# Overlapping the end of the input projection with the mixer-output loads, and splitting the residual reloads into smaller DMAs

A Trainium2 kernel in raw Bass, reviewed for correctness before it was run.

## The reference

~~~python
import jax, jax.numpy as jnp
from jax import lax
import numpy as np
D_MODEL = 2048
BATCH = 1
SEQ = 128
DEPTH = 1
DEC_BATCH = 1
DEC_SEQ = 512
PAST_LEN = 128
GRID_W = 64
MIX_WIDTH = D_MODEL
GLA_WIDTH = MIX_WIDTH // 2
POOL_WIDTH = MIX_WIDTH - GLA_WIDTH
GLA_HEADS = 4
GLA_DV = GLA_WIDTH // GLA_HEADS
GLA_DK = GLA_DV // 2
GLA_KEY_WIDTH = GLA_HEADS * GLA_DK
GLA_GATE_RANK = 16
GLA_GATE_TEMP = 16.0
GLA_CHUNK = 64
POOL_WINDOWS = (2, 4, 8, 16)
POOL_GROUPS = len(POOL_WINDOWS)
POOL_GROUP_DIM = POOL_WIDTH // POOL_GROUPS
D_FF = ((8 * D_MODEL + 2) // 3 + 255) // 256 * 256
ALPHA = (2 * DEPTH) ** 0.25
BETA = (8 * DEPTH) ** -0.25
LN_EPS = 1e-5
Q_OFF = 0
K_OFF = Q_OFF + GLA_KEY_WIDTH
V_OFF = K_OFF + GLA_KEY_WIDTH
G_OFF = V_OFF + GLA_WIDTH
AF_OFF = G_OFF + GLA_WIDTH
AB_OFF = AF_OFF + GLA_GATE_RANK
P_OFF = AB_OFF + GLA_GATE_RANK
IN_WIDTH = P_OFF + POOL_WIDTH
kernel_name = 'hymba_gla_pool_dit_step'
def layer_norm(x, g, b):
    xf = x.astype(jnp.float32)
    mu = jnp.mean(xf, axis=-1, keepdims=True)
    var = jnp.mean(jnp.square(xf - mu), axis=-1, keepdims=True)
    y = (xf - mu) * lax.rsqrt(var + LN_EPS) * g.astype(jnp.float32) + b.astype(jnp.float32)
    return y.astype(x.dtype)
def gla_chunked(q, k, v, log_a, s0):
    B, H, L, dk = q.shape
    dv = v.shape[-1]
    n = L // GLA_CHUNK
    r = lambda t: t.reshape(B, H, n, GLA_CHUNK, t.shape[-1])
    q, k, v, log_a = r(q), r(k), r(v), r(log_a)
    b = jnp.cumsum(log_a, axis=3)
    b_last = b[..., -1:, :]
    qe = q * jnp.exp(b)
    ke = k * jnp.exp(-b)
    kd = k * jnp.exp(b_last - b)
    order = jnp.tril(jnp.ones((GLA_CHUNK, GLA_CHUNK), dtype=bool))
    A = jnp.where(order, jnp.einsum('bhncd,bhnsd->bhncs', qe, ke), 0.0)
    o_intra = jnp.einsum('bhncs,bhnsv->bhncv', A, v)
    U = jnp.einsum('bhncd,bhncv->bhndv', kd, v)
    decay = jnp.exp(b_last[..., 0, :])
    def step(S, inp):
        d, u = inp
        return d[..., None] * S + u, S
    s_final, s_before = lax.scan(step, s0, (jnp.moveaxis(decay, 2, 0), jnp.moveaxis(U, 2, 0)))
    s_before = jnp.moveaxis(s_before, 0, 2)
    o = o_intra + jnp.einsum('bhncd,bhndv->bhncv', qe, s_before)
    return o.reshape(B, H, L, dv), s_final
def _window_bounds(n, w):
    idx = jnp.arange(n)
    lo = jnp.clip(idx - w // 2, 0, n)
    hi = jnp.clip(idx - w // 2 + w, 0, n)
    return lo, hi
def pool_1d(p, w):
    L = p.shape[1]
    P = jnp.concatenate([jnp.zeros_like(p[:, :1]), jnp.cumsum(p, axis=1)], axis=1)
    lo, hi = _window_bounds(L, w)
    cnt = (hi - lo).astype(p.dtype)
    return (P[:, hi] - P[:, lo]) / cnt[None, :, None] - p
def pool_2d(p, w):
    B, L, C = p.shape
    rows = L // GRID_W
    g = p.reshape(B, rows, GRID_W, C)
    P = jnp.pad(jnp.cumsum(jnp.cumsum(g, axis=1), axis=2), ((0, 0), (1, 0), (1, 0), (0, 0)))
    lr, hr = _window_bounds(rows, w)
    lc, hc = _window_bounds(GRID_W, w)
    Ph = P[:, hr]
    Pl = P[:, lr]
    s = Ph[:, :, hc] - Pl[:, :, hc] - Ph[:, :, lc] + Pl[:, :, lc]
    cnt = ((hr - lr)[:, None] * (hc - lc)[None, :]).astype(p.dtype)
    return (s / cnt[None, :, :, None] - g).reshape(B, L, C)
def mixer(h, s0_f, s0_b, on_grid, w_in, w_a2, b_a, gla_norm_g, w_pool, pool_scale, w_out):
    B, L, _ = h.shape
    f32 = jnp.float32
    z = h @ w_in
    q, k, v, g, a_f, a_b, p = jnp.split(z, [K_OFF, V_OFF, G_OFF, AF_OFF, AB_OFF, P_OFF], axis=-1)
    heads = lambda t, d: t.astype(f32).reshape(B, L, GLA_HEADS, d).transpose(0, 2, 1, 3)
    q = heads(q, GLA_DK) * (GLA_DK ** -0.5)
    k = heads(k, GLA_DK)
    v = heads(v, GLA_DV)
    log_a_f = heads(jax.nn.log_sigmoid((a_f @ w_a2[0] + b_a[0]).astype(f32)) / GLA_GATE_TEMP, GLA_DK)
    log_a_b = heads(jax.nn.log_sigmoid((a_b @ w_a2[1] + b_a[1]).astype(f32)) / GLA_GATE_TEMP, GLA_DK)
    flip = lambda t: jnp.flip(t, axis=2)
    o_f, s_f = gla_chunked(q, k, v, log_a_f, s0_f.astype(f32))
    o_b, s_b = gla_chunked(flip(q), flip(k), flip(v), flip(log_a_b), s0_b.astype(f32))
    o = (o_f + flip(o_b)).transpose(0, 2, 1, 3)
    o = o * lax.rsqrt(jnp.mean(jnp.square(o), axis=-1, keepdims=True) + LN_EPS)
    o = o * gla_norm_g.astype(f32).reshape(GLA_HEADS, GLA_DV)
    o = o.reshape(B, L, GLA_WIDTH) * jax.nn.silu(g.astype(f32))
    pf = p.astype(f32)
    pool_fn = pool_2d if on_grid else pool_1d
    pooled = jnp.stack([pool_fn(pf[..., i * POOL_GROUP_DIM:(i + 1) * POOL_GROUP_DIM], w)
                        for i, w in enumerate(POOL_WINDOWS)], axis=2)
    y_pool = jnp.einsum('blgc,gcd->blgd', pooled, w_pool).reshape(B, L, POOL_WIDTH)
    y_pool = y_pool * pool_scale.astype(f32)
    mixed = jnp.concatenate([o, y_pool], axis=-1).astype(h.dtype)
    return mixed @ w_out, s_f, s_b
def block(x, mod, s0_f, s0_b, on_grid, w_in, w_a2, b_a, gla_norm_g, w_pool, pool_scale, w_out,
          ln1_g, ln1_b, w_gu, w_down, ln2_g, ln2_b):
    sh1, sc1, g1, sh2, sc2, g2 = jnp.split(mod, 6, axis=-1)
    h = x * (1 + sc1) + sh1
    m, s_f, s_b = mixer(h, s0_f, s0_b, on_grid, w_in, w_a2, b_a, gla_norm_g, w_pool, pool_scale, w_out)
    x = layer_norm(ALPHA * x + g1 * m, ln1_g, ln1_b)
    h = x * (1 + sc2) + sh2
    gate, up = jnp.split(h @ w_gu, 2, axis=-1)
    f = (jax.nn.silu(gate) * up) @ w_down
    x = layer_norm(ALPHA * x + g2 * f, ln2_g, ln2_b)
    return x, s_f, s_b
def setup_inputs(seed: int = 0) -> dict:
    key = jax.random.key(seed)
    ks = jax.random.split(key, 22)
    nrm = lambda k, shape, s: jax.random.normal(k, shape, jnp.float32) * s
    return {
        'x_prompt': nrm(ks[0], (BATCH, SEQ, D_MODEL), 1.0),
        'x_sample': nrm(ks[1], (DEC_BATCH, DEC_SEQ, D_MODEL), 1.0),
        'state_gla': nrm(ks[2], (DEPTH, 2, DEC_BATCH, GLA_HEADS, GLA_DK, GLA_DV), 0.5),
        'c': nrm(ks[3], (DEC_BATCH, D_MODEL), 1.0),
        'c_ctx': nrm(ks[4], (D_MODEL,), 1.0),
        'ln_in_g': 1.0 + nrm(ks[5], (D_MODEL,), 0.05),
        'ln_in_b': nrm(ks[6], (D_MODEL,), 0.02),
        'w_ada': nrm(ks[7], (DEPTH, D_MODEL, 6 * D_MODEL), 0.5 * D_MODEL ** -0.5),
        'b_ada': nrm(ks[8], (DEPTH, 6 * D_MODEL), 0.02),
        'w_in': nrm(ks[9], (DEPTH, D_MODEL, IN_WIDTH), D_MODEL ** -0.5),
        'w_a2': nrm(ks[10], (DEPTH, 2, GLA_GATE_RANK, GLA_KEY_WIDTH), GLA_GATE_RANK ** -0.5),
        'b_a': nrm(ks[11], (DEPTH, 2, GLA_KEY_WIDTH), 0.5),
        'gla_norm_g': 1.0 + nrm(ks[12], (DEPTH, GLA_WIDTH), 0.05),
        'w_pool': nrm(ks[13], (DEPTH, POOL_GROUPS, POOL_GROUP_DIM, POOL_GROUP_DIM), POOL_GROUP_DIM ** -0.5),
        'pool_scale': 1.0 + nrm(ks[14], (DEPTH, POOL_WIDTH), 0.1),
        'w_out': nrm(ks[15], (DEPTH, MIX_WIDTH, D_MODEL), BETA * MIX_WIDTH ** -0.5),
        'ln1_g': 1.0 + nrm(ks[16], (DEPTH, D_MODEL), 0.05),
        'ln1_b': nrm(ks[17], (DEPTH, D_MODEL), 0.02),
        'w_gu': nrm(ks[18], (DEPTH, D_MODEL, 2 * D_FF), D_MODEL ** -0.5),
        'w_down': nrm(ks[19], (DEPTH, D_FF, D_MODEL), BETA * D_FF ** -0.5),
        'ln2_g': 1.0 + nrm(ks[20], (DEPTH, D_MODEL), 0.05),
        'ln2_b': nrm(ks[21], (DEPTH, D_MODEL), 0.02),
    }
def reference(x_prompt, x_sample, state_gla, c, c_ctx, ln_in_g, ln_in_b, w_ada, b_ada, w_in, w_a2,
              b_a, gla_norm_g, w_pool, pool_scale, w_out, ln1_g, ln1_b, w_gu, w_down, ln2_g, ln2_b):
    xp = layer_norm(x_prompt, ln_in_g, ln_in_b)
    xs = layer_norm(x_sample, ln_in_g, ln_in_b)
    zero_state = jnp.zeros((x_prompt.shape[0], GLA_HEADS, GLA_DK, GLA_DV), jnp.float32)
    states = []
    for l in range(DEPTH):
        lw = (w_in[l], w_a2[l], b_a[l], gla_norm_g[l], w_pool[l], pool_scale[l], w_out[l],
              ln1_g[l], ln1_b[l], w_gu[l], w_down[l], ln2_g[l], ln2_b[l])
        mod_ctx = jax.nn.silu(c_ctx) @ w_ada[l] + b_ada[l]
        mod_lat = (jax.nn.silu(c) @ w_ada[l] + b_ada[l])[:, None, :]
        xp, s_f, s_b = block(xp, mod_ctx, zero_state, zero_state, False, *lw)
        states.append(jnp.stack([s_f, s_b], axis=0))
        xs, _, _ = block(xs, mod_lat, state_gla[l, 0], state_gla[l, 1], True, *lw)
    y_prompt = xp
    y_sample = xs
    new_state_gla = jnp.stack(states, axis=0).astype(x_prompt.dtype)
    return (y_prompt, y_sample, new_state_gla)
_drawn_inputs = setup_inputs
def setup_inputs(seed=0):
    import zlib
    import numpy as np
    out = dict(_drawn_inputs(seed))
    spreads = {}
    factors = {'state_gla': 8.0,
     'gla_norm_g': 21.546,
     'pool_scale': 5.799,
     'ln1_b': 2.814,
     'ln2_b': 2.772}
    for name, (base, spread) in spreads.items():
        noise = np.random.default_rng([zlib.crc32(name.encode()), seed]).standard_normal(out[name].shape)
        drawn = base * np.exp(spread * noise) if base else spread * noise
        out[name] = __import__('jax').numpy.asarray(drawn.astype(out[name].dtype))
    for name, factor in factors.items():
        out[name] = (out[name] * factor).astype(out[name].dtype)
    return out
~~~

## The kernel before

This version passed the check below.

Parts that the change does not touch are left out, as marked.

~~~python
import numpy as np
import concourse.bass as bass
from concourse import mybir
F32 = mybir.dt.float32
F32R = mybir.dt.float32r
U32 = mybir.dt.uint32
ALU = mybir.AluOpType
ACT = mybir.ActivationFunctionType
P = 128
D = 2048
KT = D // P
N_PROMPT, N_SAMPLE = 128, 512
T = N_PROMPT + N_SAMPLE
TT = T // P
HALF = T // 2
GRID_W = 64
ROWS = N_SAMPLE // GRID_W
HEADS, DK, DV = 4, 128, 256
KEYW = HEADS * DK
RANK = 16
GATE_TEMP = 16.0
CHUNK = 64
NCH = T // CHUNK
P_CH = N_PROMPT // CHUNK
WINDOWS = (2, 4, 8, 16)
GROUPW = 256
D_FF = 5632
FB = D_FF // P
ALPHA = 2.0 ** 0.25
EPS = 1e-5
UNIT = 2048
N_IN = 33
N_OUT = 16
SC, SH = 0, 1
V_OFF, G_OFF, A_OFF, P_OFF = 1024, 2048, 3072, 3104
K_ARR = 2 * RANK + 1
# ... lines 37 to 49 left out
PLAN = unit_plan()
assert len(PLAN) == N_IN
KG_ORDER = (2, 3, 0, 1)
C_IDENT, C_TRI, C_ONES, C_IND = 0, 128, 384, 512
C_EPS = 516
C_VEC = 517
V_NORM, V_PSC, V_LNIN, V_LN1, V_BADA, V_COND = 0, 8, 16, 48, 80, 144
N_VEC = 176
C_MOD = C_VEC + N_VEC
C_FOLD = C_MOD + 64
C_STAT = C_FOLD + 64
C_MV = C_STAT + 48
C_BL = C_MV + 40
C_DEC = C_BL + NCH
C_SUM = C_DEC + NCH
C_COND = C_SUM + 2
N_PERM = C_COND + 32 * KT
L_Q, L_K, L_V, L_LA, L_E, L_E3 = 0, 640, 1280, 2560, 3200, 3840
L_QE, L_KE, L_ST, L_O, L_AT, L_WA = 4480, 5120, 5760, 8320, 9600, 10240
L_PA, L_PB, L_PC, L_POOLED, L_RC, L_WP, L_STAGE = 10496, 11280, 11920, 12560, 13840, 14480, 14992
PAD = 8
PROW = GRID_W + 2 * PAD
PPR = N_PROMPT + 2 * PAD
S_XT, S_X = 0, 10240
W_U, W_MIX = 0, 10240
W_GATE = (12800, 10240)
X_FIRST, S_TMP = 10240, 15360
D_RAW = 10240
DG = 4
N_DG = FB // DG
HK = KT // 2
VER = HK * HALF
QUAD = HK * P
B11, B21, B22, T2, T3, T4, T1 = range(7)
X_SLOT = {B21: 0, B22: 2, T2: 1, T3: 3}
SLOT_AFTER = (B21, T2, B22, T3)
N_PROD = 7 * FB
A11, A12, A21, A22, S1 = range(5)
W_OF = (A11, A12, A12, A11, A21, A22, S1)
TURN_A, TURN_B = (0, 6, 7, 5), (2, 3, 4)
LOW = 16384
PRO_ROW, PRO_TMP = 0, 1024
H_RING, H_ROW = 0, 2048
F_A, F_B, F_SIL, F_HF = 0, 640, 960, 1280
G_GATE, G_BIAS, G_LN = 0, 1024, 1536
HIGH = 2560
STEP = 2048
SECTIONS = ((1, SC), (0, SH))
FIRST_STEPS = 32
RING = 3
ADA = [(2, "row", 0), (4, "col", SC), (3, "col", SH), (5, "row", 1)]
X_AFTER = {0: 1, 1: 2, 3: 3, 5: 4}
TURN_AFTER = {0: 0, 1: 1, 3: 2, 4: 3, 6: 4}
N_ADA = 16
ADA_STEPS = 4 * N_ADA
ADA_FROM, ADA_TO = 8, 88
# ... lines 106 to 160 left out
FILLS = []
SCHEDULE = add_pairs(make_schedule(), FILLS)
USES = {(kind, a, b): uses for kind, a, b, uses in SCHEDULE}
# ... lines 164 to 171 left out
STAGE = stage_uses()
STAGE_AT = {key: i for i, key in enumerate(STAGE)}
def spills_before(i, slot):
    return sum(1 for k in range(i) if k % 2 == slot and STAGE[k][0] != "v")
def chunk_order(d):
# ... lines 177 to 185 left out
FINAL = 9
def backbone(nc, x_all, state_gla, w_ada, w_in_b, wa2, w_pool_l, w_out, w_gu_b, w_down, consts,
             vecs, rcnt, rows, y_all, new_state):
    xn_d = nc.dram_tensor("normed_scratch", (TT, P, D), F32, kind="Internal").ap()
    hid_d = nc.dram_tensor("hidden_scratch", (FB, P, T), F32, kind="Internal").ap()
    mix_d = nc.dram_tensor("mixed_scratch", (KT, P, T), F32, kind="Internal").ap()
    gs_d = nc.dram_tensor("silu_g_scratch", (8, P, T), F32, kind="Internal").ap()
    mod_d = nc.dram_tensor("gates_scratch", (2, 2, D), F32, kind="Internal").ap()
# ... lines 194 to 198 left out
    perm = nc.alloc_sbuf_tensor("perm", [P, N_PERM], F32)
    with nc.sbuf_tensor("x_raw", [P, 2 * KT * T], F32) as x_raw:
        pass
    first_ring = x_raw[:, KT * T:2 * KT * T]
    x_hi = nc.alloc_sbuf_tensor("x_hi", [P, KT, T], F32R)
    x_lo = nc.alloc_sbuf_tensor("x_lo", [P, KT, T], F32R)
    raw_w = nc.alloc_sbuf_tensor("raw_w", [P, 2, UNIT], F32)
    w_hi = nc.alloc_sbuf_tensor("w_hi", [P, 2, UNIT], F32R)
    w_lo = nc.alloc_sbuf_tensor("w_lo", [P, 2, UNIT], F32R)
    with nc.sbuf_tensor("low", [P, LOW], F32) as low:
        pass
    low_r = nc.alloc_sbuf_tensor("low_r", [P, LOW], F32R)
    high = nc.alloc_sbuf_tensor("high", [P, HIGH], F32)
    ps = nc.alloc_psum_tensor("ps", [P, 8, 512], F32)
    flat_ps = ps[:, :, :].rearrange("p b c -> p (b c)")
    def sem(name):
        return nc.alloc_semaphore(name)
# ... lines 216 to 247 left out
    FIRST_USES = [[i for i in range(FIRST_STEPS) if first_slot_of(i) == n] for n in range(7)]
# ... lines 249 to 254 left out
    raw_flat = raw_w[:, :, :].rearrange("p s c -> p (s c)")
    def version(v, part, k):
        if v == B11:
            at = X_FIRST + VER * part + HALF * k
# ... lines 259 to 262 left out
        return u_half[:, part, HK * (v - T4) + k]
    def whole(v, part):
        if v == B11:
            return low_r[:, X_FIRST + VER * part:X_FIRST + VER * part + VER]
        if v in X_SLOT:
            return x_flat[part][:, VER * X_SLOT[v]:VER * X_SLOT[v] + VER]
        return u_half[:, part, HK * (v - T4):HK * (v - T4) + HK]
    def raw_version(v, part=1):
        if v in X_SLOT:
            at = KT * T * part + VER * X_SLOT[v]
# ... lines 273 to 276 left out
    h11, h12, h21, h22 = high[:, 0:VER], raw_version(T2, 0), raw_version(T3, 0), raw_version(B22)
    def weight(part, n):
        s = (n + 2) % 4
        return w_slots[part][:, QUAD * s:QUAD * s + QUAD]
# ... lines 281 to 328 left out
    final_state = sem("final_state")
    state_out = sem("state_out")
    squared = sem("squared")
    rms_done = sem("rms_done")
    o_normed = sem("o_normed")
    o_out = sem("o_out")
    staged = sem("staged")
    spilled = [sem("spilled0"), sem("spilled1")]
    pads_zero = sem("pads_zero")
    pa_ready = sem("pa_ready")
    pooled = sem("pooled")
    pool_in = sem("pool_in")
    ada_in = [sem(f"ada_in{i}") for i in range(RING)]
    ada_used = sem("ada_used")
    ada_row = sem("ada_row")
    row_out = sem("row_out")
    mix_in = [sem("mix_in0"), sem("mix_in1")]
    mix_split = sem("mix_split")
    u_in = sem("u_in")
    res_gain = sem("res_gain")
    gate_in = [sem("gate_in0"), sem("gate_in1")]
    out_filled = sem("out_filled")
    out_evac = sem("out_evac")
    ln1_moments = sem("ln1_moments")
    ln1_rstd = sem("ln1_rstd")
    scaled = sem("scaled")
    ln1_scale = sem("ln1_scale")
    ln1_normed = sem("ln1_normed")
    xn_out = sem("xn_out")
    turned2 = sem("turned2")
    h11_ready = sem("h11_ready")
# ... lines 360 to 398 left out
    OUT_ACC = TT * 4
    FU = N_IN + N_OUT
# ... lines 401 to 407 left out
    def _(sp):
        sp.dma_start(perm[:, 0:C_VEC], consts).then_inc(consts_in, 16)
        sp.dma_start(vec(0, N_VEC), vecs).then_inc(consts_in, 16)
        def load_x(t):
            if t >= 3:
                sp.wait_ge(turned, 4 * (t - 2))
            sp.dma_start(lo(S_X + (t % 3) * D, D), x_t[t]).then_inc(x_in[t % 3], 16)
        def load_first(i):
            n = first_slot_of(i)
# ... lines 417 to 421 left out
            group, part = SECTIONS[i // 4 % 2][0], i // 8
            sp.dma_start(first_slot(n), w_ada_v[group, part, i % 4]).then_inc(first_in[n], 16)
        def load_unit(u, src):
            if u >= 2:
# ... lines 426 to 440 left out
        load_unit(2, w_in_b[2])
        sp.wait_ge(h_split, KT)
        for i in range(RING):
            load_ada(i)
        for kind, a, b, uses in SCHEDULE:
# ... lines 446 to 454 left out
            elif kind == "row_store":
                x, k = USES["adasum", a, 0][0]
                sp.wait_ge(drained[x], k + 1)
                sp.dma_start(mod_d[ADA[a // 4][2], :, (a % 4) * 512:(a % 4) * 512 + 512],
                             high[0:2, H_ROW:H_ROW + 512]).then_inc(row_out, 16)
            elif kind == "wa":
                if a:
# ... lines 462 to 470 left out
            elif kind == "final":
                sp.wait_ge(final_state, g + 1)
                sp.dma_start(new_state[b, a], lo(L_ST + FINAL * 256, 256)).then_inc(state_out, 16)
            elif kind == "o_store":
                sp.wait_ge(o_normed, 2 * a + 2)
                sp.dma_start(mix_d[2 * a:2 * a + 2].rearrange("j p c -> p j c"),
                             lo(L_O, 2 * T).rearrange("p (j c) -> p j c", j=2)).then_inc(o_out, 16)
            elif kind == "main" and b == 3 and PLAN[a][0] == "p" and PLAN[a][2] == 0:
                g = PLAN[a][1]
                if g:
                    for x, k in USES["poolmm", g - 1, 0]:
                        sp.wait_ge(filled[x], k + 1)
                else:
                    sp.wait_ge(ada_used, ADA_STEPS)
                sp.dma_start(lo(L_RC, T), rcnt[g:g + 1, :].to_broadcast([P, T])).then_inc(pool_in, 16)
                sp.dma_start(lo(L_WP, 512).rearrange("p (c d) -> p c d", c=2),
                             w_pool_l[g]).then_inc(pool_in, 16)
        def load_mix(i):
            kt = KG_ORDER[i // 4] * 4 + i % 4
            base = W_MIX + (i % 2) * 2 * T
            if i >= 2:
                sp.wait_ge(mix_split, i - 1)
            sp.dma_start(lo(base, T), mix_d[kt]).then_inc(mix_in[i % 2], 16)
            if kt < 8:
                sp.dma_start(lo(base + T, T), gs_d[kt]).then_inc(mix_in[i % 2], 16)
        def load_gates(nb):
            base = W_GATE[nb % 2]
            if nb >= 2:
                sp.wait_ge(out_evac, TT * (nb - 1))
            c = slice(nb * 512, nb * 512 + 512)
            for i in range(2):
                sp.dma_start(lo(base + 512 * i, 512),
                             mod_d[0, i:i + 1, c].to_broadcast([P, 512])).then_inc(gate_in[nb % 2], 16)
            for i, row in enumerate((6, 0, 1)):
                sp.dma_start(lo(base + 1024 + 512 * i, 512),
                             rows[row:row + 1, c].to_broadcast([P, 512])).then_inc(gate_in[nb % 2], 16)
        n_out = spills_before(len(STAGE), 0), spills_before(len(STAGE), 1)
        sp.wait_ge(pooled, 8)
        for x, k in USES["poolmm", 3, 0]:
            sp.wait_ge(filled[x], k + 1)
        for x in range(2):
            sp.wait_ge(spilled[x], 16 * n_out[x])
        sp.wait_ge(o_out, 16 * HEADS)
        sp.wait_ge(row_out, 16 * 8)
        sp.wait_ge(state_out, 16 * 2 * HEADS)
        load_mix(0)
        load_mix(1)
        for x in range(2):
            sp.wait_ge(drained[x], FILLS[x])
        sp.dma_start(u_acc, x_all.rearrange("(t p) c -> p t c", p=P)).then_inc(u_in, 16)
        load_gates(0)
        for i in range(2, N_OUT):
            for m in range(4 * i - 6, min(4 * i - 2, KT)):
                load_mix(m)
            load_unit(N_IN + i, w_out_v[i // 4, KG_ORDER[i % 4]])
            if i == 5:
                sp.wait_ge(mix_split, KT)
            if i in (5, 7, 11):
                load_gates((i + 1) // 4 if i > 5 else 1)
        def load_quad(b, q):
            unit, half = 2 * b + q // 2, q % 2
            if b:
                sp.wait_ge(prod_split, 7 * (b - 1) + (4, 3, 5, 6)[q])
            else:
                sp.wait_ge(split_done, FU - 1 if q >= A21 else FU)
            sp.dma_start(quad(q), w_gu_b[unit, :, QUAD * half:QUAD * half + QUAD]).then_inc(quad_in[q], 16)
        for q in (A21, A22, A11, A12):
            load_quad(0, q)
        for t in range(TT):
            sp.wait_ge(ln1_normed, t + 1)
            sp.dma_start(xn_d[t], u_acc[:, t, :]).then_inc(xn_out, 16)
        def load_hid(j):
            if j < 2:
                sp.wait_ge(prod_done, N_PROD - 7 + B11 + 1)
            else:
                sp.wait_ge(hid_split, j - 1)
            if j < N_DG:
                for x in range(2):
                    sp.wait_ge(hid_out[x], 16 * (j + 1) * DG // 2)
            sp.dma_start(hid_raw(j), hid_d[DG * (j % N_DG):DG * (j % N_DG) + DG].rearrange(
                "k p c -> p k c")).then_inc(hid_in[j % 2], 16)
        def load_down(j):
            if j < 2:
                sp.wait_ge(prod_split, N_PROD - 7 + (4 if j == 0 else 6))
            else:
                sp.wait_ge(split_done, FU + j - 1)
            sp.dma_start(raw_w[:, j % 2, :], w_down_v[j // N_DG, j % N_DG]).then_inc(down_in[j % 2], 16)
        def store_hid(b):
            sp.wait_ge(gated, 2 * b + 2)
            sp.dma_start(hid_d[b], high[:, F_HF + T * (b % 2):F_HF + T * (b % 2) + T]).then_inc(hid_out[b % 2], 16)
        def load_down_rows(nb):
            if nb == 0:
                for x in range(2):
                    sp.wait_ge(hid_out[x], 16 * FB // 2)
            else:
                sp.wait_ge(down_evac, TT * nb)
            c = slice(nb * 512, nb * 512 + 512)
            for i in range(2):
                sp.dma_start(high[:, G_GATE + 512 * i:G_GATE + 512 * i + 512],
                             mod_d[1, i:i + 1, c].to_broadcast([P, 512])).then_inc(down_gates_in, 16)
            sp.dma_start(high[:, G_BIAS:G_BIAS + 512],
                         rows[7:8, c].to_broadcast([P, 512])).then_inc(down_gates_in, 16)
            for i in range(2):
                sp.dma_start(high[:, G_LN + 512 * i:G_LN + 512 * i + 512],
                             rows[2 + i:3 + i, c].to_broadcast([P, 512])).then_inc(down_gates_in, 16)
        for b in range(1, FB):
            load_quad(b, A12)
            load_quad(b, A11)
            if b >= 2:
                store_hid(b - 2)
            load_quad(b, A21)
            load_quad(b, A22)
        load_down(0)
        load_hid(0)
        load_down(1)
        load_hid(1)
        for b in range(FB - 2, FB):
            store_hid(b)
        load_down_rows(0)
        sp.wait_ge(prod_done, N_PROD)
        sp.wait_ge(xn_out, 16 * TT)
        sp.dma_start(u_acc, xn_d.rearrange("t p c -> p t c")).then_inc(xn_in, 16)
        for j in range(4 * N_DG):
            if j + 2 < 4 * N_DG:
                load_hid(j + 2)
                load_down(j + 2)
            if j % N_DG == 2 and j // N_DG:
                load_down_rows(j // N_DG)
        for i in range(2):
            sp.wait_ge(split_done, FU + 4 * N_DG - 1 + i)
            sp.dma_start(raw_w[:, i, :], rows[4 + i:5 + i, :].to_broadcast([P, D])).then_inc(tail_rows_in, 16)
        for t in range(TT):
            sp.wait_ge(y_done, t + 1)
            sp.dma_start(y_t[t], u_acc[:, t, :]).then_inc(y_out, 16)
        sp.wait_ge(y_out, 16 * TT)
    @block.gpsimd
    def _(pool):
        nc.gpsimd.memset(cols(C_COND, 32 * KT), 0.0).then_inc(cond_zero, 1)
        pool.wait_ge(h_split, KT)
        nc.gpsimd.memset(low[2 * RANK:K_ARR, L_AT:L_AT + T], 1.0).then_inc(ones_row, 1)
        pool.wait_ge(ada_used, ADA_STEPS)
        nc.gpsimd.memset(lo(L_PA, PPR + ROWS * PROW), 0.0).then_inc(pads_zero, 1)
        for b in range(FB):
            pool.wait_ge(quad_in[A21], 16 * (b + 1))
            pool.wait_ge(quad_in[A22], 16 * (b + 1))
            if b:
                pool.wait_ge(prod_split, 7 * b)
            else:
                pool.wait_ge(mix_split, KT)
            nc.gpsimd.tensor_tensor(quad(S1), quad(A21), quad(A22), ALU.add).then_inc(s1_formed, 1)
            pool.wait_ge(quad_in[A11], 16 * (b + 1))
# ... lines 622 to 635 left out
    def _(act):
        steps = [0]
        def link(ins):
            steps[0] += 1
            ins.then_inc(act_step, 1)
            act.wait_ge(act_step, steps[0])
        def split_in(u):
            s = u % 2
            act.wait_ge(raw_in[s], 16 * (u // 2 + 1))
            if u >= 2:
                act.wait_ge(unit_used, u - 1)
            nc.scalar.activation(w_hi[:, s, :], raw_w[:, s, :], ACT.Copy).then_inc(w_hi_done, 1)
        act.wait_ge(consts_in, 32)
# ... lines 649 to 692 left out
        def stage_free(i):
# ... lines 694 to 699 left out
            else:
                act.wait_ge(spilled[i % 2], 16 * spills_before(i - 1, i % 2))
        def evac(n):
            kind, h, j, _ = PLAN[n]
            act.wait_ge(unit_used, n + 1)
            if n == 0:
                act.wait_ge(h_split, KT)
            if kind == "a":
                for half in range(2):
# ... lines 709 to 726 left out
            elif kind == "g":
# ... lines 728 to 732 left out
                act.wait_ge(zin_evac, n + 1)
                act.dma_start(gs_d[2 * h + j], stage_slot(i)).then_inc(spilled[i % 2], 16)
            else:
                act.wait_ge(pads_zero, 1)
# ... lines 737 to 748 left out
        for kind, a, b, uses in SCHEDULE:
# ... lines 750 to 753 left out
            elif kind == "vT":
# ... lines 755 to 759 left out
                nc.scalar.activation(tiles(lo(L_V, TT * DV), DV)[:, :, b * P:(b + 1) * P],
                                     tiles(pair(x)), ACT.Copy).then_inc(drained[x], 1)
            elif kind == "gate":
                x, k = uses[0]
                e = lo(L_E, T)
                act.wait_ge(gate_split, g + 1)
                nc.scalar.activation(e, pair(x), ACT.Abs).then_inc(drained[x], 1)
                act.wait_ge(drained[x], k + 1)
                link(nc.scalar.activation(e, e, ACT.Exp, scale=-1.0))
                nc.scalar.activation(e, e, ACT.Ln, bias=1.0).then_inc(softplus, 1)
            elif kind == "cum":
# ... lines 771 to 776 left out
                nc.scalar.activation(lo(L_E, T), pair(x), ACT.Exp,
                                     scale=-1.0).then_inc(drained[x], 1)
            elif kind == "score":
                x, k = uses[1]
                act.wait_ge(filled[x], k + 1)
                nc.scalar.activation(lo(L_LA, T), pair(x), ACT.Copy).then_inc(drained[x], 1)
            elif kind == "square":
                for x, k in USES["mix", a, 1]:
                    act.wait_ge(drained[x], k + 1)
                nc.scalar.activation(lo(L_E, 2 * T), lo(L_O, 2 * T), ACT.Square).then_inc(squared, 1)
            elif kind == "norm":
                x, k = uses[0]
                act.wait_ge(filled[x], k + 1)
                nc.scalar.activation(lo(L_LA, T), pair(x), ACT.Ln, scale=1.0 / DV,
                                     bias=cols(C_EPS, 1)).then_inc(drained[x], 1)
                act.wait_ge(drained[x], k + 1)
                nc.scalar.activation(lo(L_LA, T), lo(L_LA, T), ACT.Exp, scale=-0.5).then_inc(rms_done, 1)
            elif kind == "poolmm":
                for blk, (x, k) in enumerate(uses):
# ... lines 796 to 798 left out
                    nc.scalar.activation(stage_slot(i), pair(x), ACT.Copy,
                                         scale=vec(V_PSC + 2 * a + blk, 1)).then_inc(drained[x], 1)
                    act.wait_ge(drained[x], k + 1)
                    act.dma_start(mix_d[8 + 2 * a + blk], stage_slot(i)).then_inc(spilled[i % 2], 16)
            elif kind == "adarow":
                act.wait_ge(ada_used, 4 * a + 4)
                rows_out = sum(1 for i in range(a) if ADA[i // 4][1] == "row")
                if a and ADA[(a - 1) // 4][1] == "row":
                    act.wait_ge(row_out, 16 * rows_out)
                elif a:
                    xx, kk = USES["adacol", a - 1, 0][0]
                    act.wait_ge(filled[xx], kk + 1)
                nc.scalar.activation(high[:, H_ROW:H_ROW + 512], ps[:, 3, :], ACT.Copy).then_inc(ada_row, 1)
            elif kind == "adasum":
                x, k = uses[0]
                act.wait_ge(filled[x], k + 1)
                nc.scalar.activation(high[0:2, H_ROW:H_ROW + 512], pair(x, 512)[0:2, :],
                                     ACT.Copy).then_inc(drained[x], 1)
        act.wait_ge(u_in, 16)
        for t in range(TT):
            nc.scalar.activation(u_acc[:, t, :], u_acc[:, t, :], ACT.Identity, bias=mv(TT + t, 3),
                                 scale=mv(TT + t, 2)).then_inc(x_normed, 1)
        for u in range(N_IN + 2, FU):
            split_in(u)
        def prod_round(n):
            b, i = divmod(n, 7)
            if n < 4:
                act.wait_ge(unit_used, FU - 1 if n < 2 else FU)
            else:
                act.wait_ge(prod_done, n - 3)
            if i < 2:
                act.wait_ge(quad_in[i], 16 * (b + 1))
            elif i == 2:
                act.wait_ge(s4_formed, b + 1)
            elif i == 3:
# ... lines 834 to 866 left out
        act.wait_ge(folded, 5)
        act.wait_ge(unit_used, FU)
        for k in range(HK):
            fold_low(k, 0, h21, h21_ready)
# ... lines 871 to 891 left out
        def hid_round(j):
            act.wait_ge(hid_in[j % 2], 16 * (j // 2 + 1))
            if j < 4:
                act.wait_ge(prod_done, N_PROD - 7 + SLOT_AFTER[j] + 1)
            else:
                act.wait_ge(down_used, j - 3)
            nc.scalar.activation(hid_slot(x_hi, j), hid_raw(j), ACT.Copy).then_inc(hid_hi, 1)
        def down_round(j):
            act.wait_ge(down_in[j % 2], 16 * (j // 2 + 1))
            if j < 2:
                act.wait_ge(prod_done, N_PROD - 2 + 2 * j)
            else:
                act.wait_ge(down_used, j - 1)
            nc.scalar.activation(w_hi[:, (j + 1) % 2, :], raw_w[:, j % 2, :], ACT.Copy).then_inc(down_hi, 1)
        for n in range(N_PROD):
            b, i = divmod(n, 7)
            if i == 1:
                act.wait_ge(prod_done, n)
                if b == 0:
                    act.wait_ge(t_formed, 1)
# ... lines 912 to 934 left out
    def _(dve):
        steps = [0]
        def link(ins):
            steps[0] += 1
            ins.then_inc(dve_step, 1)
            dve.wait_ge(dve_step, steps[0])
        def split_rest(u):
            s = u % 2
            dve.wait_ge(w_hi_done, u + 1)
# ... lines 944 to 1051 left out
        for kind, a, b, uses in SCHEDULE:
# ... lines 1053 to 1073 left out
            elif kind == "cum":
# ... lines 1075 to 1085 left out
                nc.vector.tensor_tensor(lo(L_E3, T), lo(L_K, T), lo(L_E3, T), ALU.mult).then_inc(kd_done, 1)
                dve.wait_ge(drained[x], k + 1)
                nc.vector.tensor_tensor(lo(L_KE, T), lo(L_K, T), lo(L_E, T), ALU.mult).then_inc(ke_done, 1)
            elif kind == "score":
# ... lines 1090 to 1093 left out
                mask = tri(b).bitcast(U32).unsqueeze(1).to_broadcast([P, TT, P])
                nc.vector.copy_predicated(tiles(lo(L_E3, T)), mask, tiles(pair(xa))).then_inc(drained[xa], 1)
            elif kind == "outer":
                pr, sa = chunk_order(b)
# ... lines 1098 to 1100 left out
                if g:
                    dve.wait_ge(state_out, 16 * g)
                dve.wait_ge(state_in, 16 * (g + 1))
                for i, c in enumerate(order):
# ... lines 1105 to 1118 left out
                    elif i % 4 == 3 or i == len(order) - 1:
                        ins.then_inc(drained[x], 1)
                        dve.wait_ge(drained[x], k + 1)
                    else:
                        link(ins)
            elif kind == "mix":
                for dv, (x, k) in enumerate(uses):
                    o = lo(L_O + dv * T, T)
                    dve.wait_ge(filled[x], k + 1)
                    if b == 0:
                        if a:
                            dve.wait_ge(o_out, 16 * a)
                        nc.vector.tensor_copy(o, pair(x)).then_inc(drained[x], 1)
                    else:
                        xx, kk = USES["mix", a, 0][dv]
                        dve.wait_ge(drained[xx], kk + 1)
                        nc.vector.tensor_tensor(o, o, pair(x), ALU.add).then_inc(drained[x], 1)
            elif kind == "norm":
                dve.wait_ge(rms_done, a + 1)
                for dv in range(2):
                    o = lo(L_O + dv * T, T)
                    nc.vector.scalar_tensor_tensor(o, o, vec(V_NORM + 2 * a + dv, 1), lo(L_LA, T),
                                                   ALU.mult, ALU.mult).then_inc(o_normed, 1)
                heads_normed += 1
            elif kind == "pool":
                n = [i for i, p in enumerate(PLAN) if p[:3] == ("p", a, b)][0]
                dve.wait_ge(zin_evac, n + 1)
                pool_tile(a, b)
        n_in = [0, 0]
        split_rest(N_IN + 1)
        dve.wait_ge(unit_used, N_IN)
        for i in range(KT):
            kt = KG_ORDER[i // 4] * 4 + i % 4
            base = W_MIX + (i % 2) * 2 * T
            n_in[i % 2] += 32 if kt < 8 else 16
            dve.wait_ge(mix_in[i % 2], n_in[i % 2])
            if kt < 8:
                link(nc.vector.tensor_tensor(lo(base, T), lo(base, T), lo(base + T, T), ALU.mult))
            split_tile(lo(base, T), kt, mix_split)
            if i in (7, 11):
                split_rest(N_IN + 2 + (i - 7) // 4)
        def prod_rest(n):
            dve.wait_ge(prod_hi, n + 1)
            nc.vector.tensor_tensor(weight(1, n), quad(W_OF[n % 7]), weight(0, n).bitcast(F32),
                                    ALU.subtract).then_inc(prod_split, 1)
        xa, ka = USES["adacol", 11, 0][0]
        dve.wait_ge(drained[xa], ka + 1)
        fold_norm(V_LN1, 0, KT)
        stat1 = cols(C_COND, 24 * TT).rearrange("p (t c) -> p t c", t=TT)
        for nb in range(4):
            base = W_GATE[nb % 2]
            dve.wait_ge(gate_in[nb % 2], 80 * (nb // 2 + 1))
            for i in range(2):
# ... lines 1172 to 1188 left out
            for t in range(TT):
# ... lines 1190 to 1195 left out
                else:
                    dve.wait_ge(unit_used, N_IN + 4 * nb + 4)
                link(nc.vector.tensor_tensor(acc, acc, gate, ALU.mult))
                nc.vector.scalar_tensor_tensor(blk, blk, ALPHA, acc, ALU.mult, ALU.add).then_inc(out_evac, 1)
# ... lines 1200 to 1228 left out
        for c in range(2):
            part = slice(c * VER // 2, (c + 1) * VER // 2)
            version_rest(whole(B11, 1)[:, part], h11[:, part], whole(B11, 0)[:, part], c + 1)
        dve.wait_ge(unit_used, FU)
        for k in range(HK):
            fold_high(k, 1, h12, h12_ready)
        dve.wait_ge(h12_ready, HK)
        dve.wait_ge(turned2, 4 * HK)
        dve.wait_ge(xn_out, 16 * TT)
        difference(raw_version(T1), by_token(h12), by_token(h11))
        version_rest(whole(B21, 1), h21, whole(B21, 0), 3)
# ... lines 1240 to 1264 left out
        def post(m):
# ... lines 1266 to 1271 left out
            if i == 2:
                return
            dve.wait_ge(prod_done, m + 1)
            if i == 1:
                dve.wait_ge(first_copy, b + 1)
# ... lines 1277 to 1312 left out
        for nb in range(4):
            at = G_GATE
            for g in range(N_DG):
                j = N_DG * nb + g
                if j + 2 < 4 * N_DG:
                    hid_rest(j + 2)
                if g == 6:
                    dve.wait_ge(down_gates_in, 80 * (nb + 1))
                    for i in range(2):
                        row = high[:, at + 512 * i:at + 512 * i + 512]
                        nc.vector.tensor_tensor(row, row, high[:, G_BIAS:G_BIAS + 512],
                                                ALU.add).then_inc(down_gates, 1)
                    dve.wait_ge(down_gates, 2 * nb + 2)
                    dve.wait_ge(xn_in, 16)
                    for t in range(TT):
                        blk = u_acc[:, t, nb * 512:nb * 512 + 512]
                        nc.vector.tensor_tensor(blk, blk, high[:, G_LN:G_LN + 512],
                                                ALU.mult).then_inc(ln1_gained, 1)
                    for t in range(TT):
                        blk = u_acc[:, t, nb * 512:nb * 512 + 512]
                        dve.wait_ge(ln1_gained, TT * nb + t + 1)
                        ins = nc.vector.tensor_tensor(blk, blk, high[:, G_LN + 512:G_LN + 1024], ALU.add)
                    link(ins)
            for t in range(TT):
                i = TT * nb + t
                gate = high[:, at + (0 if t == 0 else 512):at + (0 if t == 0 else 512) + 512]
                blk = u_acc[:, t, nb * 512:nb * 512 + 512]
                acc = ps[:, (i + 5) % 8, :]
                if t < TT - 1:
                    dve.wait_ge(down_filled, (TT - 1) * nb + t + 1)
                else:
                    dve.wait_ge(down_used, N_DG * (nb + 1))
                link(nc.vector.tensor_tensor(acc, acc, gate, ALU.mult))
                nc.vector.scalar_tensor_tensor(blk, blk, ALPHA, acc, ALU.mult, ALU.add).then_inc(down_evac, 1)
# ... lines 1347 to 1363 left out
    def _(pe):
# ... lines 1365 to 1371 left out
                    pe.wait_ge(turned_out, 4 * t + b - 1)
                for k in range(4):
                    c = (4 * b + k) * P
                    ins = nc.tensor.transpose(ps[:, 4 + b % 2, k * P:(k + 1) * P],
                                              lo(S_X + (t % 3) * D + c, P), ident)
                ins.then_inc(turned, 1)
        def ada_step(bank, tile, m, done):
            for j in range(4):
                ins = mm(ps[32 * j:32 * j + 32, bank, :], cond_pad[:, 4 * m + j, :], tile[:, j, :],
                         start=m == 0, stop=m == 3)
            ins.then_inc(done, 1)
        def main_part(n, b):
            for half in range(2):
                for k in range(4 * b, 4 * b + 4):
                    wh = w_hi[:, n % 2, k * P:(k + 1) * P]
                    wl = w_lo[:, n % 2, k * P:(k + 1) * P]
                    out = ps[:, main_bank(n, half), 0:HALF]
                    xh = x_hi[:, k, half * HALF:(half + 1) * HALF]
                    xl = x_lo[:, k, half * HALF:(half + 1) * HALF]
                    if n < 2 and half == 0:
                        pe.wait_ge(h_split, k + 1)
                    if n >= 2 and k == 0:
                        i = 2 * (n - 2) + half
                        pe.wait_ge(zin_evac, 1 if i < 2 else 2 if i == 2 else 3 + (i - 3) // 2)
                    mm(out, wh, xh, start=k == 0, stop=False)
                    mm(out, wh, xl, start=False, stop=False)
                    ins = mm(out, wl, xh, start=False, stop=k == KT - 1)
            if b == 3:
                ins.then_inc(unit_used, 1)
        def first_cols(i):
            pe.wait_ge(mod_rows, i + 1)
            pe.wait_ge(sums_ready, 1)
            if i < 2:
                pe.wait_ge(turned_out, 4 * TT)
            else:
                pe.wait_ge(mod_cols, i - 1)
            for k in range(4):
                c = PRO_ROW + 512 * (i % 2) + k * P
                ins = mm(ps[:, 4 + i % 2, 2 * k:2 * k + 2], high[:, c:c + P], group_sum,
                         start=True, stop=True)
            ins.then_inc(mod_turned, 1)
        used = [0] * 7
# ... lines 1414 to 1443 left out
        def take(x, k):
            if k:
                pe.wait_ge(drained[x], k)
        for kind, a, b, uses in SCHEDULE:
            g = scan_index(a, b) if kind in ("gate", "cum", "score", "outer", "mix") else 0
# ... lines 1449 to 1499 left out
            elif kind == "outer":
                xs, ks = USES["score", a, b][1]
                pe.wait_ge(drained[xs], ks + 1)
                for xv, kv in (USES["vT", a, 0][0], USES["vT", a, 1][0]):
                    pe.wait_ge(drained[xv], kv + 1)
                pr, sa = chunk_order(b)
                order = pr + sa[:-1]
# ... lines 1507 to 1516 left out
            elif kind == "mix":
                slots = state_slot(b)
                xs, ks = USES["score", a, b][0]
                pe.wait_ge(drained[xs], ks + 1)
                for xo, ko in USES["outer", a, b]:
                    pe.wait_ge(drained[xo], ko + 1)
                for dv, (x, k) in enumerate(uses):
                    take(x, k)
# ... lines 1525 to 1557 left out
            elif kind == "adacol":
# ... lines 1559 to 1564 left out
                ins.then_inc(filled[x], 1)
        pe.wait_ge(zin_evac, N_IN)
        for x in range(2):
            pe.wait_ge(drained[x], FILLS[x])
        for nb in range(4):
            for kg in range(4):
# ... lines 1571 to 1573 left out
                for t in range(TT):
# ... lines 1575 to 1591 left out
                    elif t == TT - 1:
                        ins.then_inc(unit_used, 1)
        def turn_half(bank, kt, half):
            out = ps[:, bank, 0:HALF]
            c = kt * P
# ... lines 1597 to 1643 left out
        for n in range(N_PROD):
# ... lines 1645 to 1647 left out
            for k in range(HK):
# ... lines 1649 to 1656 left out
                ins = mm(prod_bank(n), wl, version(v, 0, k), start=False, stop=k == HK - 1)
            ins.then_inc(prod_done, 1)
        for nb in range(4):
            for g in range(N_DG):
                j = N_DG * nb + g
                s = (j + 1) % 2
                pe.wait_ge(split_done, FU + j + 1)
                pe.wait_ge(hid_split, j + 1)
                if j == 0:
                    pe.wait_ge(posted, 4 * FB - 3)
                if j == N_DG:
                    pe.wait_ge(posted, 4 * FB)
                for t in range(TT):
                    i = TT * nb + t
# ... lines 1671 to 1705 left out
def kernel(x_prompt, x_sample, state_gla, c, c_ctx, ln_in_g, ln_in_b, w_ada, b_ada, w_in, w_a2, b_a,
# ... lines 1707 to 1746 left out
    args = {n: nc.dram_tensor(n, a.shape, F32, kind="ExternalInput").ap() for n, a in arrays.items()}
    args["y_all"] = nc.dram_tensor("y_all", (T, D), F32, kind="ExternalOutput").ap()
    args["new_state"] = nc.dram_tensor("new_state", (2, HEADS, DK, DV), F32, kind="ExternalOutput").ap()
# ... lines 1750 to 1754 left out
~~~

## The change

The change removes stalls at two phase boundaries. The last input unit runs its K groups in `KG_ORDER` and signals each group, so that the vector engine can overwrite those `x_hi`/`x_lo` tiles early. Each mixed tile is loaded as soon as its own spill or head store has landed. The residual `x` comes in per token tile, with weight splits moved ahead of its normalisation, and the LN1 result is reloaded one 512-column block at a time in the down projection.

~~~diff
--- before.py
+++ after.py
@@ -337,8 +337,9 @@
     pads_zero = sem("pads_zero")
     pa_ready = sem("pa_ready")
     pooled = sem("pooled")
     pool_in = sem("pool_in")
+    last_part = sem("last_part")
     ada_in = [sem(f"ada_in{i}") for i in range(RING)]
     ada_used = sem("ada_used")
     ada_row = sem("ada_row")
     row_out = sem("row_out")
@@ -489,8 +490,13 @@
             kt = KG_ORDER[i // 4] * 4 + i % 4
             base = W_MIX + (i % 2) * 2 * T
             if i >= 2:
                 sp.wait_ge(mix_split, i - 1)
+            key = ("g", kt // 2, kt % 2) if kt < 8 else ("y", kt // 2 - 4, kt % 2)
+            at = STAGE_AT[key]
+            sp.wait_ge(spilled[at % 2], 16 * spills_before(at + 1, at % 2))
+            if kt < 8:
+                sp.wait_ge(o_out, 16 * (kt // 2 + 1))
             sp.dma_start(lo(base, T), mix_d[kt]).then_inc(mix_in[i % 2], 16)
             if kt < 8:
                 sp.dma_start(lo(base + T, T), gs_d[kt]).then_inc(mix_in[i % 2], 16)
         def load_gates(nb):
@@ -507,23 +513,26 @@
         n_out = spills_before(len(STAGE), 0), spills_before(len(STAGE), 1)
         sp.wait_ge(pooled, 8)
         for x, k in USES["poolmm", 3, 0]:
             sp.wait_ge(filled[x], k + 1)
-        for x in range(2):
-            sp.wait_ge(spilled[x], 16 * n_out[x])
-        sp.wait_ge(o_out, 16 * HEADS)
-        sp.wait_ge(row_out, 16 * 8)
-        sp.wait_ge(state_out, 16 * 2 * HEADS)
         load_mix(0)
         load_mix(1)
-        for x in range(2):
-            sp.wait_ge(drained[x], FILLS[x])
-        sp.dma_start(u_acc, x_all.rearrange("(t p) c -> p t c", p=P)).then_inc(u_in, 16)
-        load_gates(0)
         for i in range(2, N_OUT):
             for m in range(4 * i - 6, min(4 * i - 2, KT)):
                 load_mix(m)
             load_unit(N_IN + i, w_out_v[i // 4, KG_ORDER[i % 4]])
+            if i == 3:
+                for x in range(2):
+                    sp.wait_ge(spilled[x], 16 * n_out[x])
+                    sp.wait_ge(drained[x], FILLS[x])
+                sp.wait_ge(o_out, 16 * HEADS)
+                sp.wait_ge(row_out, 16 * 8)
+                sp.wait_ge(state_out, 16 * 2 * HEADS)
+            if i in (3, 4):
+                for t in range(2 * i - 6, 3 * i - 7):
+                    sp.dma_start(u_acc[:, t, :], x_t[t]).then_inc(u_in, 16)
+            if i == 4:
+                load_gates(0)
             if i == 5:
                 sp.wait_ge(mix_split, KT)
             if i in (5, 7, 11):
                 load_gates((i + 1) // 4 if i > 5 else 1)
@@ -561,11 +570,14 @@
         def load_down_rows(nb):
             if nb == 0:
                 for x in range(2):
                     sp.wait_ge(hid_out[x], 16 * FB // 2)
+                sp.wait_ge(prod_done, N_PROD)
+                sp.wait_ge(xn_out, 16 * TT)
             else:
                 sp.wait_ge(down_evac, TT * nb)
             c = slice(nb * 512, nb * 512 + 512)
+            sp.dma_start(u_acc[:, :, c], xn_d.rearrange("t p c -> p t c")[:, :, c]).then_inc(xn_in, 16)
             for i in range(2):
                 sp.dma_start(high[:, G_GATE + 512 * i:G_GATE + 512 * i + 512],
                              mod_d[1, i:i + 1, c].to_broadcast([P, 512])).then_inc(down_gates_in, 16)
             sp.dma_start(high[:, G_BIAS:G_BIAS + 512],
@@ -583,19 +595,16 @@
         load_down(0)
         load_hid(0)
         load_down(1)
         load_hid(1)
-        for b in range(FB - 2, FB):
-            store_hid(b)
-        load_down_rows(0)
-        sp.wait_ge(prod_done, N_PROD)
-        sp.wait_ge(xn_out, 16 * TT)
-        sp.dma_start(u_acc, xn_d.rearrange("t p c -> p t c")).then_inc(xn_in, 16)
+        store_hid(FB - 2)
         for j in range(4 * N_DG):
             if j + 2 < 4 * N_DG:
                 load_hid(j + 2)
                 load_down(j + 2)
-            if j % N_DG == 2 and j // N_DG:
+            if j == 0:
+                store_hid(FB - 1)
+            if j % N_DG == 2:
                 load_down_rows(j // N_DG)
         for i in range(2):
             sp.wait_ge(split_done, FU + 4 * N_DG - 1 + i)
             sp.dma_start(raw_w[:, i, :], rows[4 + i:5 + i, :].to_broadcast([P, D])).then_inc(tail_rows_in, 16)
@@ -813,13 +822,15 @@
                 x, k = uses[0]
                 act.wait_ge(filled[x], k + 1)
                 nc.scalar.activation(high[0:2, H_ROW:H_ROW + 512], pair(x, 512)[0:2, :],
                                      ACT.Copy).then_inc(drained[x], 1)
-        act.wait_ge(u_in, 16)
+        split_in(N_IN + 2)
+        split_in(N_IN + 3)
         for t in range(TT):
+            act.wait_ge(u_in, 16 * (t + 1))
             nc.scalar.activation(u_acc[:, t, :], u_acc[:, t, :], ACT.Identity, bias=mv(TT + t, 3),
                                  scale=mv(TT + t, 2)).then_inc(x_normed, 1)
-        for u in range(N_IN + 2, FU):
+        for u in range(N_IN + 4, FU):
             split_in(u)
         def prod_round(n):
             b, i = divmod(n, 7)
             if n < 4:
@@ -1144,20 +1155,22 @@
                 n = [i for i, p in enumerate(PLAN) if p[:3] == ("p", a, b)][0]
                 dve.wait_ge(zin_evac, n + 1)
                 pool_tile(a, b)
         n_in = [0, 0]
-        split_rest(N_IN + 1)
-        dve.wait_ge(unit_used, N_IN)
         for i in range(KT):
             kt = KG_ORDER[i // 4] * 4 + i % 4
+            if i == KT - 4:
+                dve.wait_ge(unit_used, N_IN)
+            elif i % 4 == 0:
+                dve.wait_ge(last_part, i // 4 + 1)
             base = W_MIX + (i % 2) * 2 * T
             n_in[i % 2] += 32 if kt < 8 else 16
             dve.wait_ge(mix_in[i % 2], n_in[i % 2])
             if kt < 8:
                 link(nc.vector.tensor_tensor(lo(base, T), lo(base, T), lo(base + T, T), ALU.mult))
             split_tile(lo(base, T), kt, mix_split)
-            if i in (7, 11):
-                split_rest(N_IN + 2 + (i - 7) // 4)
+            if i in (5, 9, 13):
+                split_rest(N_IN + 1 + (i - 5) // 4)
         def prod_rest(n):
             dve.wait_ge(prod_hi, n + 1)
             nc.vector.tensor_tensor(weight(1, n), quad(W_OF[n % 7]), weight(0, n).bitcast(F32),
                                     ALU.subtract).then_inc(prod_split, 1)
@@ -1322,9 +1335,9 @@
                         row = high[:, at + 512 * i:at + 512 * i + 512]
                         nc.vector.tensor_tensor(row, row, high[:, G_BIAS:G_BIAS + 512],
                                                 ALU.add).then_inc(down_gates, 1)
                     dve.wait_ge(down_gates, 2 * nb + 2)
-                    dve.wait_ge(xn_in, 16)
+                    dve.wait_ge(xn_in, 16 * (nb + 1))
                     for t in range(TT):
                         blk = u_acc[:, t, nb * 512:nb * 512 + 512]
                         nc.vector.tensor_tensor(blk, blk, high[:, G_LN:G_LN + 512],
                                                 ALU.mult).then_inc(ln1_gained, 1)
@@ -1380,25 +1393,29 @@
                 ins = mm(ps[32 * j:32 * j + 32, bank, :], cond_pad[:, 4 * m + j, :], tile[:, j, :],
                          start=m == 0, stop=m == 3)
             ins.then_inc(done, 1)
         def main_part(n, b):
+            part = KG_ORDER[b] if n == N_IN - 1 else b
             for half in range(2):
-                for k in range(4 * b, 4 * b + 4):
+                for k in range(4 * part, 4 * part + 4):
+                    first, last = b == 0 and k % 4 == 0, b == 3 and k % 4 == 3
                     wh = w_hi[:, n % 2, k * P:(k + 1) * P]
                     wl = w_lo[:, n % 2, k * P:(k + 1) * P]
                     out = ps[:, main_bank(n, half), 0:HALF]
                     xh = x_hi[:, k, half * HALF:(half + 1) * HALF]
                     xl = x_lo[:, k, half * HALF:(half + 1) * HALF]
                     if n < 2 and half == 0:
                         pe.wait_ge(h_split, k + 1)
-                    if n >= 2 and k == 0:
+                    if n >= 2 and first:
                         i = 2 * (n - 2) + half
                         pe.wait_ge(zin_evac, 1 if i < 2 else 2 if i == 2 else 3 + (i - 3) // 2)
-                    mm(out, wh, xh, start=k == 0, stop=False)
+                    mm(out, wh, xh, start=first, stop=False)
                     mm(out, wh, xl, start=False, stop=False)
-                    ins = mm(out, wl, xh, start=False, stop=k == KT - 1)
+                    ins = mm(out, wl, xh, start=False, stop=last)
             if b == 3:
                 ins.then_inc(unit_used, 1)
+            elif n == N_IN - 1:
+                ins.then_inc(last_part, 1)
         def first_cols(i):
             pe.wait_ge(mod_rows, i + 1)
             pe.wait_ge(sums_ready, 1)
             if i < 2:
~~~

## The check

The check is the build for the chip, then a run in the instruction-level simulator with its race detector on. The run must end, and the outputs must be finite and agree with the reference within bounds. The ways it can end:

A. it passes
B. a data race: two accesses to the same memory (SBUF, PSUM or DRAM) that nothing orders, a PSUM bank conflict among them
C. a semaphore race: a wait that different increments can meet, or an increment or clear that is not ordered with a wait and can change what the wait sees
D. deadlock or hang: instructions wait on each other for ever, whether the build finds the cycle, the simulator stops, or the run times out
E. NaN or inf turns up in an output or on the way
F. wrong values: finite, but they differ from the reference by more than the check allows
G. a read of memory that was never written or still holds another tile's data, or an access out of bounds
H. the build refuses the kernel: no space, an operand or instruction that the hardware rules do not allow, or a check of the builder such as low-precision accumulation
I. the chip stops the program with an error

## The review, before the run

**Early overwrite of x_hi/x_lo.** Unit 32 now visits groups 2, 3, 0, 1.
- `first` is true only at `b == 0 and k % 4 == 0`, here k=8. `last` is true only at b=3, here k=7. Each half therefore has one start and one stop.
- DVE writes kt 8..11 after `last_part` 1, 12..15 after 2, 0..3 after 3, and 4..7 after `unit_used` 33. Each set is the group PE has just finished in both halves. Safe.

**Mix loads.** The slots cover low 10240..12800, the old L_WA, L_PA, L_PB, L_PC and the head of L_POOLED.
- SP still waits for `pooled` 8 and the last `poolmm` fill.
- Its schedule loop has already passed `o_store` 3, which waited for `o_normed` 8. The gate matmuls that read L_WA are therefore finished.
- L_STAGE starts at 14992, outside these slots.
- `spills_before(at + 1, at % 2)` includes the wanted spill. Spills of one parity are serial through `stage_free`.
- `o_out` has one store in flight, because DVE waits `16 * a` before it reuses L_O. The indices 2h+j and 8+2g+blk match kt.
- The key name `"y"` relies on the hidden `stage_uses`.

**Regions reused later.** `u_acc` is low 0..10240 and gate slot 0 is 12800..15360. Both are loaded after the full set of waits moved to `i == 3`. Safe.

**Deadlock.**
- `split_rest` 34, 35 and 36 now follow mix tiles 5, 9 and 13.
- `split_in(35)` needs unit 33 used (mix_split 4) and `load_unit(35)`, which follows load_mix(5) and also needs mix_split 4.
- `split_in(36)` needs unit 34 used (mix_split 8, split 34) and load_mix(9), which needs mix_split 8.
- `load_unit(37)` needs split 35, after tile 9. No cycle found.
- ACT's residual work now follows both splits. Neither split depends on an output evacuation, since nb=0 needs none.

**Down phase.**
- `store_hid(43)` moves behind load_hid(2) and load_down(2). Those need hidden tile 0 and weight 0 split, not the last store.
- load_hid(10) is the first `load_hid` that needs all 44 stores, and it comes at j=8.
- `load_down_rows(0)` keeps the hid_out, prod_done and xn_out waits.
- `xn_in` now gets four increments of 16. Block nb+1 is issued only after `down_evac` reaches TT*(nb+1), and DVE's wait for `16 * (nb + 1)` comes before that. One DMA is in flight per wait. Safe.

**Least trusted place: `u_in`.** One DMA followed by one wait for 16 has become five DMAs on one semaphore:
`sp.dma_start(u_acc[:, t, :], x_t[t]).then_inc(u_in, 16)`.
- At i=3 tiles 0 and 1 go out back to back. At i=4 tiles 2, 3 and 4 do. SP never waits on `u_in` between them.
- ACT runs `act.wait_ge(u_in, 16 * (t + 1))` and then reads and rewrites `u_acc[:, t, :]`.
- The Trainium skill's DMA page says a DMA's 16 counts come from engines that finish independently, and that completion is not FIFO per issuing engine. Two DMAs in flight on one semaphore can fill each other's count.
- With tiles 0 and 1 outstanding, 10 counts from tile 0 and 6 from tile 1 satisfy `u_in >= 16` while part of tile 0 is missing. The waits for 48 and 64 have the same ambiguity; 80 is unambiguous.
- ACT reaches this loop after `split_in(36)`. That usually gives the DMAs time to land, but it orders nothing.
- The visible older code avoids this pattern. `x_in[t % 3]`, `mix_in[i % 2]`, `quad_in[q]` and `hid_in[j % 2]` are per slot, and some other sums are awaited whole, as in `16 * TT`.

Values would probably still be right in the simulated timing, so the first complaint should come from the semaphore check. A semaphore per tile, or a single wait for 80, would close it.

**Numerics.** Only the last unit's accumulation order changes, which is negligible. Shapes of the sliced `u_acc` and `xn_d` match at [128, 5, 512].

Chances: A 0.27, B 0.06, C 0.57, D 0.04, E 0.01, F 0.02, G 0.01, H 0.02, I 0.00.

Forecast: C.

## The result

The version failed with a semaphore race.

~~~text
SemaphoreRace: Activation (I-2555) waits for semaphore $172 u_in >= 16, which can be met by SP (I-445) (incremented it to 16) and also by SP (I-446) (incremented it to 32): on hardware the wait may pass after either.
~~~

## The repair

A later version passed the same check. Against the failing version:

~~~diff
--- before.py
+++ after.py
@@ -339,19 +339,19 @@
     pooled = sem("pooled")
     pool_in = sem("pool_in")
     last_part = sem("last_part")
     ada_in = [sem(f"ada_in{i}") for i in range(RING)]
     ada_used = sem("ada_used")
     ada_row = sem("ada_row")
     row_out = sem("row_out")
     mix_in = [sem("mix_in0"), sem("mix_in1")]
     mix_split = sem("mix_split")
-    u_in = sem("u_in")
+    u_in = [sem("u_in0"), sem("u_in1")]
     res_gain = sem("res_gain")
     gate_in = [sem("gate_in0"), sem("gate_in1")]
     out_filled = sem("out_filled")
     out_evac = sem("out_evac")
     ln1_moments = sem("ln1_moments")
     ln1_rstd = sem("ln1_rstd")
     scaled = sem("scaled")
     ln1_scale = sem("ln1_scale")
     ln1_normed = sem("ln1_normed")
@@ -523,19 +523,19 @@
             if i == 3:
                 for x in range(2):
                     sp.wait_ge(spilled[x], 16 * n_out[x])
                     sp.wait_ge(drained[x], FILLS[x])
                 sp.wait_ge(o_out, 16 * HEADS)
                 sp.wait_ge(row_out, 16 * 8)
                 sp.wait_ge(state_out, 16 * 2 * HEADS)
             if i in (3, 4):
                 for t in range(2 * i - 6, 3 * i - 7):
-                    sp.dma_start(u_acc[:, t, :], x_t[t]).then_inc(u_in, 16)
+                    sp.dma_start(u_acc[:, t, :], x_t[t]).then_inc(u_in[i - 3], 16)
             if i == 4:
                 load_gates(0)
             if i == 5:
                 sp.wait_ge(mix_split, KT)
             if i in (5, 7, 11):
                 load_gates((i + 1) // 4 if i > 5 else 1)
         def load_quad(b, q):
             unit, half = 2 * b + q // 2, q % 2
             if b:
@@ -820,19 +820,19 @@
                 nc.scalar.activation(high[:, H_ROW:H_ROW + 512], ps[:, 3, :], ACT.Copy).then_inc(ada_row, 1)
             elif kind == "adasum":
                 x, k = uses[0]
                 act.wait_ge(filled[x], k + 1)
                 nc.scalar.activation(high[0:2, H_ROW:H_ROW + 512], pair(x, 512)[0:2, :],
                                      ACT.Copy).then_inc(drained[x], 1)
         split_in(N_IN + 2)
         split_in(N_IN + 3)
         for t in range(TT):
-            act.wait_ge(u_in, 16 * (t + 1))
+            act.wait_ge(u_in[0 if t < 2 else 1], 32 if t < 2 else 48)
             nc.scalar.activation(u_acc[:, t, :], u_acc[:, t, :], ACT.Identity, bias=mv(TT + t, 3),
                                  scale=mv(TT + t, 2)).then_inc(x_normed, 1)
         for u in range(N_IN + 4, FU):
             split_in(u)
         def prod_round(n):
             b, i = divmod(n, 7)
             if n < 4:
                 act.wait_ge(unit_used, FU - 1 if n < 2 else FU)
             else:
~~~

## Why

**The fault.** The failing version loads the residual in five DMAs that all count on one semaphore:

`sp.dma_start(u_acc[:, t, :], x_t[t]).then_inc(u_in, 16)`

The loop `for t in range(2 * i - 6, 3 * i - 7)` gives tiles 0 and 1 at `i == 3` and tiles 2, 3 and 4 at `i == 4`. No line on SP waits on `u_in` between them. The Activation loop then waits for partial sums:

`act.wait_ge(u_in, 16 * (t + 1))`

That is 16, 32, 48, 64 and 80.

**How the message comes about.** Only these five DMAs raise `u_in`, and the first two are issued back to back. The only wait for 16 is trip t=0 of the Activation loop, so it is the wait named in the message. The values 16 and 32 in the message make I-445 and I-446 the first and second increments, which by issue order are tiles 0 and 1.

Tile 1's DMA is issued without tile 0's completion being known, so its counts can help reach 16. For example, all 16 engines may be writing both tiles. If ten have finished tile 0 and six of those have also finished tile 1, the sum is 16 while six shares of tile 0 are missing. The wait is meant to say "tile 0 has landed" and does not.

The waits for 48 and 64 have the same form. Only 80 needs every increment. The message names the first of them; the others are read from the code.

The version before had one DMA into the whole of `u_acc` and one wait for 16, so no other increment could meet it.

Nothing else orders the pair. `split_in(N_IN + 3)` waits for the load of unit 36. SP issues that load at `i == 3`, before the `u_acc` DMAs. It can only delay Activation.

**The repair.** `u_in = [sem("u_in0"), sem("u_in1")]` and `.then_inc(u_in[i - 3], 16)` give each burst its own semaphore. `act.wait_ge(u_in[0 if t < 2 else 1], 32 if t < 2 else 48)` then waits for the whole of it: two DMAs make 32, three make 48. No proper subset of the increments reaches the awaited value, so passing means that every tile of the group has landed. This is a cure and not a silenced check. Its price is that tile 0 waits for tile 1, and tile 2 for tiles 3 and 4.

All changed lines of the repair belong to this fault. The rest of the change stays as it was and passes with the repair: `last_part`, the order in the last input unit, the per-tile spill waits, the moved weight splits and the block reload under `xn_in`.

`xn_in` also takes four increments against rising waits. It is sound because `sp.wait_ge(down_evac, TT * nb)` holds each DMA after the first back until the wait for the one before it has passed.

**Not settled.** The run does not show whether the failing version's values would have been right, since only the race is reported. A semaphore per tile, which would keep the finer overlap, is not run.

## On a chip

It could do harm on a chip. The Trainium skill's DMA page reports stale partitions on trn2 when two DMAs in flight shared a semaphore and the wait was for a running multiple of 16; here Activation could also normalise missing bytes in place and then have the late DMA write raw `x` over its result. Whether the two splits ahead of the loop would hide this in practice is not shown.

## The review in hindsight

The review was right, in both cause and letter. The deciding step was to count DMAs in flight per wait: five on `u_in` with "SP never waits on `u_in` between them", set against waits for `16 * (t + 1)`. It named the wait for 16 and tiles 0 and 1, which the message bears out.

Applying the same test to `xn_in` was equally useful. There the count also rises by 16 per trip, but each DMA waits for a consumer that has already passed the previous wait. The review called it safe, and the repaired version keeps it and passes.

One flaw: "Values would probably still be right in the simulated timing" rests on the remark that `split_in(36)` usually gives the DMAs time to land, which no printed line settles, and the run does not show it. The chance of 0.27 left on a pass was also high, since no line had been found that closes the `u_in` suspicion.

## What to carry to other kernels

When one large DMA is split into several, look again at its semaphore: a wait for part of the sum is ambiguous as soon as a later DMA on that semaphore can be in flight together with one that the wait is meant to cover. Two ways to remove that ambiguity are to wait for the whole sum of the burst, with no later DMA on that semaphore yet in flight, and to give each separately awaited DMA its own semaphore. Where one semaphore carries a rising count, check that each next DMA or burst is held back until a wait has shown the one before to have landed, as the consumer's wait does for `xn_in`.
